# A change to a kernel

A Trainium2 kernel in raw Bass. Each change is traced through the code before it is run; then its result is given, and at the end why.

## The inputs

From the reference program:

~~~python
D_MODEL = 1024
BATCH = 1
SEQ = 1024
DEPTH = 1
D_MIX = D_MODEL
SB_HEAD_DIM = 64
D_SB = D_MIX // 2
SB_HEADS = D_SB // SB_HEAD_DIM
BLOCK_Q = 128
D_LRU = D_MIX // 4
LRU_BLOCKS = 4
LRU_BLOCK = D_LRU // LRU_BLOCKS
LRU_CONV_WIDTH = 4
LRU_C = 8.0
D_CONF = D_MIX // 4
CONF_CONV_WIDTH = 31
D_IN = 3 * D_SB + 2 * D_LRU + 2 * D_CONF
N_GROUPS = 4
EXPERTS_PER_GROUP = 8
N_EXPERTS = N_GROUPS * EXPERTS_PER_GROUP
TOP_K_FINE = 2
D_EXPERT = D_MODEL // 2
MOE_BLOCK = 256
EPS = 1e-6
DEPTH_2 = 2
GRID_W = 64
CTX_LEN = 256
DEEPNORM_ALPHA = (2 * DEPTH_2) ** 0.25
DEEPNORM_BETA = (8 * DEPTH_2) ** -0.25
LN_EPS = 1e-6
N_EVEN = (DEPTH_2 + 1) // 2
N_ODD = DEPTH_2 // 2
GLA_HEADS = 4
GLA_DK = 64
GLA_DV = 128
GLA_QK_W = GLA_HEADS * GLA_DK
GLA_V_W = GLA_HEADS * GLA_DV
GLA_GATE_RANK = 16
GLA_TAU = 16.0
GLA_CHUNK = 64
MLA_HEADS = 8
MLA_NOPE = 64
MLA_ROPE = 32
MLA_V = 64
MLA_Q_RANK = 256
MLA_KV_RANK = 128
MLA_V_W = MLA_HEADS * MLA_V
MLA_SCALE = (MLA_NOPE + MLA_ROPE) ** -0.5
def setup_inputs(seed=0):
    out = dict(first_inputs(seed))
    for name, value in second_inputs(seed + 1).items():
        if name != "x":
            out[name + "_2"] = value
    return out
def setup_inputs(seed=0):
    import zlib
    import numpy as np
    out = dict(_drawn_inputs(seed))
    spreads = {}
    factors = {'k_norm_g': 2.785,
     'lru_ba': 8.0,
     'lru_bx': 6.201,
     'conf_ln_b': 4.255,
     'conf_pw_b': 2.903,
     'ctx_2': 8.0,
     'c_ctx_2': 4.153,
     'ada_b_2': 5.148,
     'gla_b_2': 8.0,
     'gla_norm_g_2': 8.0,
     'mla_q_norm_g_2': 8.0,
     'mla_w_uq_2': 6.905,
     'mla_kv_norm_g_2': 8.0,
     'sgu_b_2': 4.841}
    for name, (base, spread) in spreads.items():
        noise = np.random.default_rng([zlib.crc32(name.encode()), seed]).standard_normal(out[name].shape)
        drawn = base * np.exp(spread * noise) if base else spread * noise
        out[name] = jnp.asarray(drawn.astype(out[name].dtype))
    for name, factor in factors.items():
        out[name] = (out[name] * factor).astype(out[name].dtype)
    return out
~~~

## The kernel

This version passes the check below. Parts that the changes do not touch are left out, as marked.

~~~python
from contextlib import ExitStack
import concourse.bass as bass
from concourse import mybir
F32 = mybir.dt.float32
F32R = mybir.dt.float32r
I32 = mybir.dt.int32
U32 = mybir.dt.uint32
ALU = mybir.AluOpType
ACT = mybir.ActivationFunctionType
AX = mybir.AxisListType.X
ADD, SUB, MUL, MAX, MIN = ALU.add, ALU.subtract, ALU.mult, ALU.max, ALU.min
EPS = 1e-6
# ... lines 13 to 16 left out
    def up(self, *key):
        self.n += self.step
        assert not Signal.settled or self.count[key] == self.n, (self.sem, key)
        self.count[key] = self.n
        return self.sem, self.step
    def at(self, *key):
        return self.sem, self.count[key] if Signal.settled else self.count.get(key, 0)
# ... lines 24 to 26 left out
    def up(self, *key):
        return self.base.up(self.stage, *key)
    def at(self, *key):
        return self.base.at(self.stage, *key)
# ... lines 31 to 42 left out
    def wait_ge(self, sem, value):
        if value > self.had.get(id(sem), 0):
            self.had[id(sem)] = value
            self.e.wait_ge(sem, value)
    def then(self, ins, sig, *key):
        ins.then_inc(*sig.up(*key))
        self.wait_ge(*sig.at(*key))
class Ring:
    def __init__(self, banks):
        self.banks, self.bank, self.before, self.empty = banks, {}, {}, {}
        self.start()
    def start(self):
        self.at, self.held = {}, {}
    def take(self, key, order):
        n = self.at.get(order, 0)
        self.at[order] = n + 1
        return self.take_bank(key, order[n % len(order)])
    def take_bank(self, key, b):
        self.bank[key] = b
        self.before[key] = self.held.get(b)
        self.held[b] = key
        return self.banks[b]
    def ps(self, *key):
        return self.banks[self.bank[key]]
# ... lines 67 to 74 left out
NT = 8
D = 1024
# ... lines 77 to 118 left out
def build(nc, A, out):
    constants_at = {}
    at = 0
# ... lines 122 to 126 left out
    NC = at
    ctx = ExitStack()
    with ctx:
        MEM = ctx.enter_context(nc.sbuf_tensor("mem", [128, 401 * K4 // 2], F32))
        mem_at = nc.sbuf_base - 401 * K4 * 2
        CS = ctx.enter_context(nc.sbuf_tensor("cst", [128, NC - 256], F32))
        SM = ctx.enter_context(nc.sbuf_tensor("small", [128, 534], F32))
        PSM = ctx.enter_context(nc.psum_tensor("psm", [128, 8, 512], F32))
        PB = Ring([PSM[:, i, :] for i in range(8)])
# ... lines 136 to 140 left out
        def load(name):
            return sig(name, 16)
        def mem(kb, shape, p=128):
            n = 1
            for s in shape:
                n *= s
            o = round(kb * K4)
            ap = MEM[0:p, o:o + n]
            if len(shape) == 2:
                ap = ap.rearrange("p (a b) -> p a b", a=shape[0])
            if len(shape) == 3:
                ap = ap.rearrange("p (a b c) -> p a b c", a=shape[0], b=shape[1])
            return ap
# ... lines 154 to 159 left out
        def cst(name):
            o, n = constants_at[name]
            return CS[:, o:o + n]
# ... lines 163 to 168 left out
        def mm(p, o, l, r, start, stop):
            return p.e.matmul(o, l, r, start=start, stop=stop, skip_group_check=True)
# ... lines 171 to 174 left out
        ALL = (0, 1, 2, 3, 4, 5, 6, 7)
        def take(p, *key, order=ALL):
            ps = PB.take(key, order)
            for count in PB.emptied(*key):
                p.wait_ge(*count)
            return ps
# ... lines 181 to 190 left out
        epsc = small(1)
        LN_EXP = "natural_log_exp_and_others"
        def rsqrt(p, o, src, n, s, *key):
            p.then(p.e.activation(o, src, ACT.Ln, scale=1.0 / n, bias=epsc[0:o.shape[0], 0:1]), s, "ln", *key)
            return p.e.activation(o, o, ACT.Exp, scale=-0.5)
        X = mem(0, [NT, D])
        W0, W1, W2 = 64, 80, 96
        TB = 184.5
        xs = A["x"][0].rearrange("(t p) d -> p t d", p=128)
        class Pieces:
# ... lines 201 to 224 left out
            def fetch(self, p, i, *first):
                kb, srcs, R, n = self.pieces[i]
                for count in first:
                    p.wait_ge(*count)
                if self.prior[i] in self.free:
                    p.wait_ge(*self.free[self.prior[i]])
                for j, (src, o, m) in enumerate(srcs):
                    p.e.dma_start(mem(kb + 8, [R, n])[:, :, o:o + m], src).then_inc(*self.loads[kb].up(self.name, i, j))
            def frees(self, i, count):
                self.free[i] = count
            def landed(self, i):
                kb, srcs, _, _ = self.pieces[i]
                return self.loads[kb].at(self.name, i, len(srcs) - 1)
            def split_scalar(self, p, i):
                kb, _, R, n = self.pieces[i]
                w = R // 2 * n
                p.wait_ge(*self.landed(i))
                for q in range(2):
                    h, _ = self.halves(kb, w, q)
                    p.e.activation(h, mem(kb + 8, [R * n])[:, w * q:w * q + w], ACT.Copy).then_inc(*self.hi_done.up(i, q))
            def split_vector(self, p, i):
                kb, _, R, n = self.pieces[i]
                w = R // 2 * n
                p.wait_ge(*self.landed(i))
                for q in range(2):
                    h, l = self.halves(kb, w, q)
                    p.wait_ge(*self.hi_done.at(i, q))
                    p.e.tensor_tensor(l, mem(kb + 8, [R * n])[:, w * q:w * q + w], h.bitcast(F32), SUB
                                      ).then_inc(*self.lo_done.up(i, q))
        slot_in = {kb: load(f"slot{kb}_in") for kb in (64, 72, 80, 88, 96, 104, 112, 128, 144, 147, 160)}
        def piece(kb, src, col, n=256):
            return kb, [(src[:, :, col:col + n], 0, n)], 8, n
        def wide(k0, k1, src, col):
# ... lines 258 to 265 stand in the diff
        bnb = small(24)
        mv = small(16)
        mvv = mv.rearrange("p (t k) -> p t k", k=2)
        rs8 = small(8)
        nb8 = small(8)
        sq8 = small(8)
        def bn_row(p, s, i, src, *key):
# ... lines 273 to 275 left out
            p.e.bn_aggr(mvv[:, i, :], b).then_inc(*s.up("mv", i, *key))
        class Turned:
            def __init__(self, name, n, get, center, dst, scale, shift, at=range(112, 144, 4)):
                self.n, self.get, self.center, self.dst, self.scale, self.shift, self.name = n, get, center, dst, scale, shift, name
                self.tmp = [mem(at[i], [D]) for i in range(n)]
                self.pe, self.act, self.dve = sig(name + "_turned"), sig(name + "_act"), sig(name + "_dve")
            def all_there(self):
# ... lines 283 to 343 stand in the diff
                    if self.shift is None:
                        o = p.e.activation(h, src, ACT.Copy, scale=self.scale[:, c:c + 1])
                    else:
                        if c % 2:
                            p.wait_ge(*self.dve.at("mod", q, c))
                        else:
                            p.then(p.e.activation(src, src, ACT.Identity, scale=self.scale[:, c:c + 1], bias=self.shift[:, c:c + 1]),
                                   self.act, "mod", q, c)
                        o = p.e.activation(h, src, ACT.Copy)
                    o.then_inc(*self.act.up("hi", q, c))
            def mod_vector(self, p, q, c, m):
# ... lines 355 to 363 stand in the diff
                        self.mod_vector(p, q, c, m)
                    p.wait_ge(*self.act.at("hi", q, c))
                    if self.shift is None:
                        o = p.e.scalar_tensor_tensor(l, src, self.scale[:, c:c + 1], h.bitcast(F32), MUL, SUB)
                    else:
# ... lines 369 to 375 stand in the diff
        rows = mem(150, [256])
        ct = small(94)
        ctv = ct.rearrange("p (j r) -> p j r", j=2)
        XRP = mem(160, [2, 1027])
        XG = mem(168.25, [2, 1024])
        UP = mem(176.25, [2, 1054])
        gw = mem(TB + 12, [4, 128])
        CSQ = [small(1), small(1)]
        CDB, CLG, CLB, CPB, LCW, LCB, LBA, LBX, LAM, ONG = 31, 32, 33, 34, 35, 39, 40, 41, 42, 43
# ... lines 385 to 395 stand in the diff
            p.e.dma_start(rows[0:31, :], A["conf_dw_w"][0]).then_inc(*columns_in.up("dw"))
            for r, nm in enumerate(("conf_dw_b", "conf_ln_g", "conf_ln_b", "conf_pw_b")):
                p.e.dma_start(rows[31 + r:32 + r, :], A[nm]).then_inc(*columns_in.up(nm))
            p.e.dma_start(rows[35:39, :], A["lru_conv_w"][0]).then_inc(*columns_in.up("cw"))
            for r, nm in enumerate(("lru_conv_b", "lru_ba", "lru_bx", "lru_lambda")):
                p.e.dma_start(rows[39 + r:40 + r, :], A[nm]).then_inc(*columns_in.up(nm))
            p.e.dma_start(rows[43:47, :], A["out_norm_g"][0].rearrange("(m n) -> m n", m=4)).then_inc(*columns_in.up("all"))
            p.e.memset(XRP[:, :, 0:3], 0.0).then_inc(*pro_pool.up("xr"))
            p.e.memset(UP[:, :, 0:30], 0.0).then_inc(*pro_pool.up("up"))
            p.then(p.e.memset(gw, 0.0), pro_pool, "gw")
            for gi, nm in enumerate(("lru_wa", "lru_wx")):
# ... lines 407 to 443 stand in the diff
        YC = mem(176.25, [2, 1024])
        w_in = A["w_in"][0].rearrange("(p c) n -> p c n", c=8)
        conf_w = [(kb, [(w_in[:, :, 2048 + 128 * j:2176 + 128 * j], 0, 128),
                        (w_in[:, :, 2304 + 128 * j:2432 + 128 * j], 128, 128)], 8, 256) for j, kb in ((0, W0), (1, W1))]
        WI = Pieces("w_in", conf_w + [piece(W0, w_in, 1536), piece(W1, w_in, 1792)] +
                    [piece((W0, W1)[q % 2], w_in, 256 * q) for q in range(4)] + wide(W2, W0, w_in, 1024), slot_in)
        in_pe, in_act, in_dve = sig("in_pe"), sig("in_act"), sig("in_dve")
# ... lines 451 to 518 stand in the diff
                        p.wait_ge(*in_pe.at("p1", j, half))
# ... lines 520 to 547 stand in the diff
                p.wait_ge(*in_pe.at("qs", 15))
# ... lines 549 to 555 stand in the diff
                p.wait_ge(*in_dve.at("qk", k - 2))
            rsqrt(p, rb[k % 2], PB.ps("qs", k), 64, in_act, "r", k).then_inc(*in_act.up("r", k))
            PB.frees(("qs", k), in_act.at("ln", "r", k))
        def project_vector(p, lru, conf):
# ... lines 560 to 574 stand in the diff
                        p.wait_ge(*in_pe.at("p1", j, half))
# ... lines 576 to 604 stand in the diff
            p.wait_ge(*in_dve.at("gk"))
            p.e.scalar_tensor_tensor(QK[:, e, 512 * half:512 * half + 512], PB.ps("qk", k), CSQ[e // 4][:, 0:1], rb[k % 2],
                                     MUL, MUL).then_inc(*in_dve.up("qk", k))
            PB.frees(("qk", k), in_dve.at("qk", k))
        la8, la8n, lt1, lt2 = small(2), small(2), small(2), small(2)
        LX = [mem(W2, [1024]), mem(W2 + 4, [1024])]
        LA, LI, LTM = mem(W2 + 8, [1024]), mem(W2 + 12, [1024]), mem(TB + 14, [512])
        def lru_tensor(p):
            yield
            yield
            for j in range(2):
# ... lines 616 to 626 stand in the diff
            p.then(p.e.activation(lt1, ctv[:, :, LAM], ACT.Abs), lru_act, "abs")
            p.then(p.e.activation(lt1, lt1, ACT.Exp, scale=-1.0), lru_act, "exp")
            p.e.activation(lt1, lt1, ACT.Ln, bias=1.0).then_inc(*lru_act.up("sp"))
            yield
            yield
            for j in range(2):
                LT = XRP[:, j, 0:1024]
                for half in range(2):
                    for g, (dst, b) in enumerate(((LA, LBA), (LI, LBX))):
                        p.wait_ge(*lru_pe.at("g", j, half, g))
                        if j:
                            p.wait_ge(*lru_dve.at("y", 0))
# ... lines 639 to 659 stand in the diff
            p.wait_ge(*lru_act.at("sp"))
            p.then(p.e.tensor_tensor(lt1, lt1, lt2, ADD), lru_dve, "sp")
            p.e.tensor_scalar(la8n, lt1, 8.0, None, MUL).then_inc(*lru_dve.up("lan"))
            p.e.tensor_scalar(la8, lt1, -8.0, None, MUL).then_inc(*lru_dve.up("la"))
            p.wait_ge(*pro_pool.at("xr"))
            for j in range(2):
                p.wait_ge(*in_dve.at("xr", 1, 1))
                p.then(p.e.tensor_scalar(LX[j], XRP[:, j, 3:1027], tap(j, LCW + 3), tap(j, LCB), MUL, ADD), lru_dve, "c3", j)
                for i in range(3):
                    o = p.e.scalar_tensor_tensor(LX[j], XRP[:, j, i:i + 1024], tap(j, LCW + i), LX[j], MUL, ADD)
                    if i < 2:
                        p.then(o, lru_dve, "c", j, i)
                o.then_inc(*lru_dve.up("x", j))
# ... lines 673 to 685 stand in the diff
                p.then(p.e.tensor_tensor(LT, LT, LI, MUL), lru_dve, "ui", j)
                p.then(p.e.tensor_tensor(LT, LT, LX[j], MUL), lru_dve, "u", j)
                yield
                p.wait_ge(*lru_act.at("a", j))
# ... lines 690 to 696 stand in the diff
        def conf_tensor(p):
            for _ in range(62):
                yield
            for half in range(2):
# ... lines 701 to 709 left out
                p.wait_ge(*conf_act.at("sq", half, 1))
# ... lines 711 to 724 left out
        def conf_scalar(p):
            for _ in range(62):
                yield
            for half in range(2):
# ... lines 729 to 731 left out
                for j in range(2):
# ... lines 733 to 735 left out
                    p.e.activation(CQ[:, j, :], CA[:, j, s0], ACT.Square).then_inc(*conf_act.up("sq", half, j))
# ... lines 737 to 739 left out
                rsqrt(p, CR, PB.ps("cs", half), 256, conf_act, "r", half).then_inc(*conf_act.up("r", half))
# ... lines 741 to 748 left out
                for j in range(2):
                    yield
                    p.wait_ge(*conf_pe.at("pw", half, j))
                    p.e.activation(YC[:, j, s0], PB.ps("cw", half, j), ACT.Identity, bias=tap(j, CPB)
                                   ).then_inc(*conf_act.up("y", half, j))
                    PB.frees(("cw", half, j), conf_act.at("y", half, j))
# ... lines 755 to 763 stand in the diff
                    d = p.e.scalar_tensor_tensor(CA[:, j, :], UP[:, j, i:i + 1024], tap(j, i), CA[:, j, :], MUL, ADD)
# ... lines 765 to 814 left out
        def attention_sync(p):
# ... lines 816 to 819 left out
            for i in range(NT):
                if i == 6:
                    p.wait_ge(*wo_dve.at(5))
                p.e.dma_start(X[:, i, :], xs[:, i, :]).then_inc(*x_in[i].up("again"))
        def steps_tensor(p):
            p.wait_ge(*at_act.at("step"))
            for i in range(NT + 1):
                if i < NT:
                    ps = take_bank(p, i % 4, "dv", i)
                    p.wait_ge(*in_dve.at("v", i))
# ... lines 830 to 851 left out
        def keys_tensor(p, s):
            hp, qt = ITEMS[s]
            n = 128 * qt + 128
            for c in range(1 + qt // 4):
                k, w = CHUNK.index((s, c)), min(512, n - 512 * c)
                if s == 0:
                    p.wait_ge(*in_dve.at("qk", 15))
# ... lines 859 to 893 left out
        def turn_left_copy(p, s):
            hp, qt = ITEMS[s]
            G = s // 2
            for b in range(1 + qt // 2):
# ... lines 898 to 901 left out
                elif G == 0:
                    p.wait_ge(*in_pe.at("v", 7))
# ... lines 904 to 1147 left out
        LT = mem(60, [512])
# ... lines 1149 to 1158 left out
            p.then(p.e.tensor_tensor(sq8, mvv[:, :, 0], mvv[:, :, 0], MUL), n2_dve, "sq")
            p.e.tensor_tensor(sq8, sq8, mvv[:, :, 1], ADD).then_inc(*n2_dve.up("ms"))
# ... lines 1161 to 1246 left out
            p.then(p.e.tensor_tensor(o, o, iota, ADD), rt_dve, "at", *key)
# ... lines 1248 to 1282 left out
            p.then(e.tensor_tensor(G1, s2, wg_, MUL), rt_dve, "g1")
# ... lines 1284 to 1303 left out
            p.then(e.tensor_scalar(OV, PO, float(CAP), None, ALU.is_ge), rt_dve, "over")
# ... lines 1305 to 1435 left out
        def turn_tensor(p, n):
            k = n % 2
            p.wait_ge(*rows_in[k].at(n))
            for q in range(2):
                ps = take_bank(p, q, "x", n, q)
                for c in range(4):
                    last = p.e.transpose(ps[:, 128 * c:128 * c + 128], XGB[k][:, 4 * q + c::8], cst("ident"))
                last.then_inc(*moe_pe.up("x", n, q))
# ... lines 1444 to 1705 left out
        for key in ("l0", "c0", "l1"):
# ... lines 1707 to 1715 left out
        HC = two_rows(64, 192, 256)
        HL = two_rows(32, 0, T)
# ... lines 1718 to 1743 left out
                p.e.tensor_scalar(SCL[key], SCL[key], 1.0, None, ADD).then_inc(*ev_dve.up("scale", key))
# ... lines 1745 to 1774 left out
        for n_, key in enumerate(plain):
# ... lines 1776 to 1817 left out
        def by_tokens_tensor(p, name, i, w, row):
            src, nrm, t0 = (HC, nC, 128 * row) if row < 2 else (HL, nL, 128 * (row - 2))
# ... lines 1820 to 1905 left out
        for src, gain, nj, chunks in ((CKV.unsqueeze(1), kvc, 1, ((0, 256), (256, 512), (768, 512))), (CQL, qnc, 2, ((0, 512), (512, 512)))):
# ... lines 1907 to 1991 left out
        def decays_scalar(p, u):
            tau, k = u // 2, u % 2
            GB, QM, KM, QE, KD, E1, E2, DC = SETS[k]
            bias = gbc[:, 2 * k + tau:2 * k + tau + 1]
# ... lines 1996 to 2019 left out
        def decays_vector(p, u):
            tau, k = u // 2, u % 2
            GB, QM, KM, QE, KD, E1, E2, DC = SETS[k]
            bias = gbc[:, 2 * k + tau:2 * k + tau + 1]
# ... lines 2024 to 2061 left out
        def gla_tensor(p):
            run(decays_tensor(p, 0), 100)
            for u, tau, k in UNITS:
# ... lines 2065 to 2080 left out
                order = state_order(k)
# ... lines 2082 to 2151 left out
        def gla_vector(p):
# ... lines 2153 to 2159 left out
            for u, tau, k in UNITS:
                DC = SETS[k][7]
                ahead = decays_vector(p, u + 1) if u < 3 else iter(())
                order = state_order(k)
# ... lines 2164 to 2166 left out
                p.e.tensor_copy(SS[:, order[0], :], PB.ps("s0", u)[:, 0:128]).then_inc(*gl_dve.up("s", u, 0))
# ... lines 2168 to 2291 left out
                p.e.activation(MV[:, i, :], PB.ps("mv", i), ACT.Copy).then_inc(*up_act.up("mv", i))
# ... lines 2293 to 2330 left out
                p.e.tensor_copy(MV[:, i, :], PB.ps("mv", i)).then_inc(*up_dve.up("mv", i))
# ... lines 2332 to 2469 left out
        class Post:
# ... lines 2471 to 2487 left out
            def split_scalar(self, p):
                self.before(p)
                y, w = self.parts
                for j in range(8):
                    p.e.activation(y.hi[j], self.tile(j), ACT.Copy).then_inc(*self.act.up("y", j))
                for j in range(8):
                    p.wait_ge(*self.w_in[j // 4].at())
                    p.e.activation(w.hi[j], self.W[:, j, :], ACT.Copy).then_inc(*self.act.up("w", j))
            def split_vector(self, p):
                self.before(p)
                y, w = self.parts
                for j in range(8):
                    p.wait_ge(*self.act.at("y", j))
                    p.e.tensor_tensor(y.lo[j], self.tile(j), y.hi[j].bitcast(F32), SUB).then_inc(*self.dve.up("y", j))
                for j in range(8):
                    p.wait_ge(*self.w_in[j // 4].at())
                    p.wait_ge(*self.act.at("w", j))
                    p.e.tensor_tensor(w.lo[j], self.W[:, j, :], w.hi[j].bitcast(F32), SUB).then_inc(*self.dve.up("w", j))
# ... lines 2506 to 2548 left out
                    p.e.scalar_tensor_tensor(nb8[:, i:i + 1], mvv[:, i, 0:1], -1.0, rs8[:, i:i + 1], MUL, MUL).then_inc(*self.dve.up("nb", i))
# ... lines 2550 to 2660 left out
        def odd_scalar(p):
# ... lines 2662 to 2697 left out
            for i in range(4):
                for part in range(2):
                    p.wait_ge(*od_pe.at("ab", i, part))
                    p.e.activation(AB.hi[2 * i + part], PB.ps("ab", i, part), ACT.Copy).then_inc(*od_act.up("ab", i, part))
                if i == 1:
                    WD.split_scalar(p, 11)
        def odd_vector(p):
# ... lines 2705 to 2714 left out
            for i in range(8):
                p.wait_ge(*od_act.at("v", i))
                for g_ in range(4):
                    n_ = 4 * i + g_
                    p.then(p.e.bn_stats(VST[:, n_, :], VT[:, i, 128 * g_:128 * g_ + 128]), od_dve, "bn", n_)
                    p.e.bn_aggr(VMV[:, n_, :], VST[:, n_, :]).then_inc(*od_dve.up("mv", n_))
                if i == 5:
                    WD.split_vector(p, 2)
            for n, (name, j0) in enumerate(CHANNELS):
# ... lines 2724 to 2730 left out
                for j, half in JH:
                    k = 2 * (j0 + j) + half
                    if name == "f" and half:
# ... lines 2734 to 2740 left out
                        p.e.tensor_tensor(FO[:, j0 + j, 1:512], FA[j], back, SUB).then_inc(*od_dve.up("f", j0 + j))
# ... lines 2742 to 2767 left out
            for i in range(4):
                for part in range(2):
                    p.wait_ge(*od_act.at("ab", i, part))
                    p.e.tensor_tensor(AB.lo[2 * i + part], PB.ps("ab", i, part), AB.hi[2 * i + part].bitcast(F32), SUB
                                      ).then_inc(*od_dve.up("ab", i, part))
# ... lines 2773 to 2782 left out
        def out_of_dft(p, g_):
# ... lines 2784 to 2788 left out
            p.e.tensor_tensor(MINUS[g_], PLUS[g_], PB.ps("dft", g_, 1), SUB).then_inc(*od_dve.up("minus", g_))
# ... lines 2790 to 2801 left out
        def out_sync(p):
            for i in range(NT):
                p.wait_ge(*post1.pool.at("x", i))
                p.e.dma_start(od[:, i, :], X[:, i, :]).then_inc(*out_done.up(i))
# ... lines 2806 to 2813 left out
        def sync(e):
# ... lines 2815 to 2826 left out
            post1.sync(p)
# ... lines 2828 to 2835 stand in the diff
            w_out_tensor(p)
# ... lines 2837 to 2850 left out
        def scalar(e):
            p = On(e)
            norm1_scalar(p)
            conf = conf_scalar(p)
# ... lines 2855 to 2867 left out
            post0.split_scalar(p)
            post0.scalar(p)
            odd_scalar(p)
            p.e.preload_act_table_set(LN_EXP)
# ... lines 2872 to 2878 stand in the diff
            attention_vector(p, conf)
# ... lines 2880 to 2935 left out
~~~

## The check

Each version is built for the chip and then run in the instruction-level simulator with its race detector on. The run must end, and the outputs must be finite and agree with the reference within bounds. A version can fail by a data race, a semaphore race, a deadlock, NaN or inf, wrong values, a read of memory that it has not written, or a refusal by the build. The simulator fills memory that was never written with NaN and refuses most reads of bytes that still belong to an earlier tile.

## Change 1, to the kernel above

~~~diff
--- before.py
+++ after.py
@@ -258,8 +258,8 @@
             return [(kb, [(src[:, 4 * q:4 * q + 4, col:col + 512], 0, 512)], 4, 512) for q, kb in enumerate((k0, k1))]
         def joined(a, b):
             return Two(a.hi + b.hi, a.lo + b.lo)
-        def proj3(p, key, w, col, src, t0, m=128, n=512):
-            ps = take(p, *key)
+        def proj3(p, key, w, col, src, t0, m=128, n=512, order=ALL):
+            ps = take(p, *key, order=order)
             for c in range(8):
                 last = mm3(p, ps[0:m, 0:n], w, src, c, slice(col, col + m), slice(t0, t0 + n), c == 0, c == 7)
             return last
@@ -283,61 +283,65 @@
                 return self.dve.at("lo", (self.n + 3) // 4 - 1, 7)
             def half_there(self, q):
                 return self.dve.at("lo", q, 7)
-            def stats_vector(self, p, arrived):
-                n = self.n
-                for i in range(n):
+            def part(self, q):
+                return range(self.n) if q is None else range(4 * q, min(4 * q + 4, self.n))
+            def stats_vector(self, p, arrived, q=None):
+                for i in self.part(q):
                     for count in arrived(i):
                         p.wait_ge(*count)
                     bn_row(p, self.dve, i, self.get(i))
-                p.wait_ge(*self.dve.at("mv", n - 1))
+                self.mean_square_vector(p, q)
+            def mean_square_vector(self, p, q=None):
+                a, b = self.part(q)[0], self.part(q)[-1] + 1
+                p.wait_ge(*self.dve.at("mv", b - 1))
                 if not self.center:
-                    p.then(p.e.tensor_tensor(sq8[:, 0:n], mvv[:, 0:n, 0], mvv[:, 0:n, 0], MUL), self.dve, "sq")
-                    p.e.tensor_tensor(sq8[:, 0:n], sq8[:, 0:n], mvv[:, 0:n, 1], ADD).then_inc(*self.dve.up("ms"))
-            def stats_scalar(self, p):
-                n = self.n
+                    p.then(p.e.tensor_tensor(sq8[:, a:b], mvv[:, a:b, 0], mvv[:, a:b, 0], MUL), self.dve, "sq", q)
+                    p.e.tensor_tensor(sq8[:, a:b], sq8[:, a:b], mvv[:, a:b, 1], ADD).then_inc(*self.dve.up("ms", q))
+            def stats_scalar(self, p, q=None):
+                a, b = self.part(q)[0], self.part(q)[-1] + 1
                 if not self.center:
-                    p.wait_ge(*self.dve.at("ms"))
-                    src = sq8[:, 0:n]
+                    p.wait_ge(*self.dve.at("ms", q))
+                    src = sq8[:, a:b]
                 else:
-                    p.wait_ge(*self.dve.at("mv", n - 1))
-                    src = mvv[:, 0:n, 1]
-                rsqrt(p, rs8[:, 0:n], src, 1, self.act, "rs").then_inc(*self.act.up("rs"))
-            def center_vector(self, p):
-                n = self.n
-                p.wait_ge(*self.act.at("rs"))
-                p.e.scalar_tensor_tensor(nb8[:, 0:n], mvv[:, 0:n, 0], -1.0, rs8[:, 0:n], MUL, MUL).then_inc(*self.dve.up("nb"))
-            def norm_vector(self, p):
+                    p.wait_ge(*self.dve.at("mv", b - 1))
+                    src = mvv[:, a:b, 1]
+                rsqrt(p, rs8[:, a:b], src, 1, self.act, "rs", q).then_inc(*self.act.up("rs", q))
+            def center_vector(self, p, q=None):
+                a, b = self.part(q)[0], self.part(q)[-1] + 1
+                p.wait_ge(*self.act.at("rs", q))
+                p.e.scalar_tensor_tensor(nb8[:, a:b], mvv[:, a:b, 0], -1.0, rs8[:, a:b], MUL, MUL).then_inc(*self.dve.up("nb", q))
+            def norm_vector(self, p, q=None):
                 if self.center:
-                    p.wait_ge(*self.dve.at("nb"))
-                p.wait_ge(*self.act.at("rs"))
-                for i in range(1, self.n, 2):
+                    p.wait_ge(*self.dve.at("nb", q))
+                p.wait_ge(*self.act.at("rs", q))
+                for i in self.part(q)[1::2]:
                     if self.center:
                         o = p.e.tensor_scalar(self.tmp[i], self.get(i), rs8[:, i:i + 1], nb8[:, i:i + 1], MUL, ADD)
                     else:
                         o = p.e.tensor_scalar(self.tmp[i], self.get(i), rs8[:, i:i + 1], None, MUL)
                     o.then_inc(*self.dve.up("norm", i))
-            def norm_scalar(self, p):
+            def norm_scalar(self, p, q=None):
                 if self.center:
-                    p.wait_ge(*self.dve.at("nb"))
-                p.wait_ge(*self.act.at("rs"))
-                for i in range(0, self.n, 2):
+                    p.wait_ge(*self.dve.at("nb", q))
+                p.wait_ge(*self.act.at("rs", q))
+                for i in self.part(q)[0::2]:
                     if self.center:
                         o = p.e.activation(self.tmp[i], self.get(i), ACT.Identity, scale=rs8[:, i:i + 1], bias=nb8[:, i:i + 1])
                     else:
                         o = p.e.activation(self.tmp[i], self.get(i), ACT.Copy, scale=rs8[:, i:i + 1])
                     o.then_inc(*self.act.up("norm", i))
-            def blocks(self):
-                return [(q, c, min(4, self.n - 4 * q)) for q in range((self.n + 3) // 4) for c in range(8)]
-            def turn_tensor(self, p):
-                for q, c, m in self.blocks():
+            def blocks(self, half=None):
+                return [(q, c, min(4, self.n - 4 * q)) for q in range((self.n + 3) // 4) for c in range(8) if half in (None, q)]
+            def turn_tensor(self, p, half=None):
+                for q, c, m in self.blocks(half):
                     ps = take(p, self.name, q, c)
                     for j in range(m):
                         i = 4 * q + j
                         p.wait_ge(*(self.dve if i % 2 else self.act).at("norm", i))
                         last = p.e.transpose(ps[:, 128 * j:128 * j + 128], self.tmp[i][:, c::8], cst("ident"))
                     last.then_inc(*self.pe.up(q, c))
-            def split_scalar(self, p):
-                for q, c, m in self.blocks():
+            def split_scalar(self, p, half=None):
+                for q, c, m in self.blocks(half):
                     s_ = slice(512 * q, 512 * q + 128 * m)
                     src, h = PB.ps(self.name, q, c)[:, 0:128 * m], self.dst.hi[c][:, s_]
                     p.wait_ge(*self.pe.at(q, c))
@@ -355,9 +359,9 @@
                 src = PB.ps(self.name, q, c)[:, 0:128 * m]
                 p.wait_ge(*self.pe.at(q, c))
                 p.e.tensor_scalar(src, src, self.scale[:, c:c + 1], self.shift[:, c:c + 1], MUL, ADD).then_inc(*self.dve.up("mod", q, c))
-            def split_vector(self, p):
-                p.wait_ge(*self.dve.at("norm", self.n // 2 * 2 - 1))
-                for q, c, m in self.blocks():
+            def split_vector(self, p, half=None):
+                p.wait_ge(*self.dve.at("norm", self.part(half)[-1] // 2 * 2 + 1 if self.n > 1 else 0))
+                for q, c, m in self.blocks(half):
                     s_ = slice(512 * q, 512 * q + 128 * m)
                     src, h, l = PB.ps(self.name, q, c)[:, 0:128 * m], self.dst.hi[c][:, s_], self.dst.lo[c][:, s_]
                     if self.shift is not None and c % 2:
@@ -369,7 +373,7 @@
                         o = p.e.tensor_tensor(l, src, h.bitcast(F32), SUB)
                     o.then_inc(*self.dve.up("lo", q, c))
                     PB.frees((self.name, q, c), self.dve.at("lo", q, c))
-        consts_in, columns_in, gates_in = load("consts_in"), load("columns_in"), load("gates_in")
+        consts_in, columns_in, gates_in, g1_in = load("consts_in"), load("columns_in"), load("gates_in"), load("g1_in")
         x_in = [load(f"x{i}_in") for i in range(NT)]
         pro_pe, pro_act, pro_dve, pro_pool = sig("pro_pe"), sig("pro_act"), sig("pro_dve"), sig("pro_pool")
         g1, gq, gk = small(8), small(1), small(1)
@@ -385,11 +389,13 @@
         def tap(j, r):
             return ctv[:, j, r:r + 1]
         def prologue_sync(p):
-            p.e.dma_start(CS[:, :], A["k_small"][:, 0:NC - 256]).then_inc(*consts_in.up())
             for i in range(NT):
-                p.e.dma_start(X[:, i, :], xs[:, i, :]).then_inc(*x_in[i].up("x"))
+                p.e.dma_start(XIN[i], xs[:, i, :]).then_inc(*x_in[i].up("x"))
+                if i == 3:
+                    p.e.dma_start(CS[:, :], A["k_small"][:, 0:NC - 256]).then_inc(*consts_in.up())
+                    WI.fetch(p, 0)
         def prologue_pool(p):
-            p.e.dma_start(g1, A["norm1_g"][0].rearrange("(p c) -> p c", c=8)).then_inc(*columns_in.up("g1"))
+            p.e.dma_start(g1, A["norm1_g"][0].rearrange("(p c) -> p c", c=8)).then_inc(*g1_in.up())
             for g, nm in ((gq, "q_norm_g"), (gk, "k_norm_g")):
                 for h in range(2):
                     p.e.dma_start(g[64 * h:64 * h + 64, :], A[nm][0].rearrange("(p c) -> p c", c=1)).then_inc(*columns_in.up(nm, h))
@@ -407,37 +413,45 @@
                 for n in range(4):
                     q = 64 * (n % 2)
                     p.e.dma_start(gw[q:q + 64, 2 * gi + n // 2, q:q + 64], A[nm][0][n]).then_inc(*gates_in.up(gi, n))
-        def prologue_tensor(p):
-            p.wait_ge(*consts_in.at())
+        def rows_tensor(p):
             p.wait_ge(*columns_in.at("all"))
             ps = take(p, "rows")
             for j in range(2):
                 last = p.e.transpose(ps[:, 47 * j:47 * j + 47], rows[0:47, 128 * j:128 * j + 128], cst("ident")[0:47, 0:47])
             last.then_inc(*pro_pe.up("rows"))
-        def prologue_vector(p):
-            p.e.memset(epsc, EPS).then_inc(*pro_dve.up("eps"))
+        def rows_vector(p):
             p.wait_ge(*pro_pe.at("rows"))
             p.e.tensor_copy(ct, PB.ps("rows")[:, 0:94]).then_inc(*pro_dve.up("ct"))
             PB.frees(("rows",), pro_dve.at("ct"))
         HT2 = two_rows(32, 0, T)
-        n1 = Turned("norm1", NT, lambda i: X[:, i, :], False, HT2, g1, None)
+        XIN = [mem(112 + 4 * i, [D]) for i in range(NT)]
+        n1 = Turned("norm1", NT, lambda i: XIN[i], False, HT2, g1, None)
         def norm1_scalar(p):
             p.e.preload_act_table_set(LN_EXP)
             p.wait_ge(*pro_dve.at("eps"))
-            p.wait_ge(*columns_in.at("all"))
-            n1.stats_scalar(p)
-            n1.norm_scalar(p)
-            n1.split_scalar(p)
+            n1.stats_scalar(p, 0)
+            n1.norm_scalar(p, 0)
+            WI.split_scalar(p, 0)
+            p.wait_ge(*g1_in.at())
+            n1.split_scalar(p, 0)
+            WI.split_scalar(p, 1)
+            n1.stats_scalar(p, 1)
+            n1.norm_scalar(p, 1)
         def norm1_vector(p):
-            n1.stats_vector(p, lambda i: [x_in[i].at("x")])
-            n1.norm_vector(p)
-            p.wait_ge(*columns_in.at("all"))
-            n1.split_vector(p)
+            p.e.memset(epsc, EPS).then_inc(*pro_dve.up("eps"))
+            n1.stats_vector(p, lambda i: [x_in[i].at("x")], 0)
+            n1.norm_vector(p, 0)
+            WI.split_vector(p, 0)
+            p.wait_ge(*g1_in.at())
+            n1.split_vector(p, 0)
+            n1.stats_vector(p, lambda i: [x_in[i].at("x")], 1)
+            WI.split_vector(p, 1)
+            n1.norm_vector(p, 1)
         QK = mem(112, [8, T])
         VH = [rounded(TB + 2 * i, 512) for i in range(NT)]
         VL = [rounded(80 + 2 * i, 512) for i in range(NT)]
         sigb = [mem(TB, [512]), mem(TB + 2, [512])]
-        sqb = [mem(TB + 4, [512]), mem(TB + 6, [512])]
+        sqb = [mem(TB + 4, [512]), mem(TB + 6, [512]), *sigb]
         rb = [mem(TB + 8, [512]), mem(TB + 10, [512])]
         XR0 = mem(160, [1024])
         YB = XG
@@ -451,68 +465,76 @@
         lru_pe, lru_act, lru_dve = sig("lru_pe"), sig("lru_act"), sig("lru_dve")
         conf_pe, conf_act, conf_dve, pw_in = sig("conf_pe"), sig("conf_act"), sig("conf_dve"), load("pw_in")
         QKT = [(e, half) for e in range(8) for half in range(2)]
-        CU = [(j, half) for j in range(2) for half in range(2)]
+        CU = [(j, half) for half in range(2) for j in range(2)]
+        QB, SB_, GB_, VB = (0, 1, 2, 3, 4), (5,), (6,), (0, 1, 2, 3, 4, 5, 6)
         def run(steps, n=1):
             for _ in range(n):
                 next(steps, None)
         def project_sync(p):
-            for i in range(8):
+            for i in range(1, 8):
                 WI.fetch(p, i)
             WI.fetch(p, 8, lru_dve.at("y", 1), lru_pe.at("g", 1, 1, 1))
             WI.fetch(p, 9)
         def project_tensor(p, lru, conf):
-            for j, half in CU:
+            n1.turn_tensor(p, 0)
+            for k, (j, half) in enumerate(CU):
+                if k == 1:
+                    n1.turn_tensor(p, 1)
+                    rows_tensor(p)
                 p.wait_ge(*WI.lo_done.at(j, 1))
                 p.wait_ge(*n1.half_there(half))
                 proj3(p, ("cg", j, half), WI.two[j], 128, HT2, 512 * half).then_inc(*in_pe.up("cg", j, half))
                 proj3(p, ("cv", j, half), WI.two[j], 0, HT2, 512 * half).then_inc(*in_pe.up("cv", j, half))
                 WI.frees(j, in_pe.at("cv", j, half))
+                run(conf, 6 * (k == 3))
             for j in range(4):
                 p.wait_ge(*WI.lo_done.at(2 + j // 2, 1))
                 for half in range(2):
                     proj3(p, ("p1", j, half), WI.two[2 + j // 2], 128 * (j % 2), HT2, 512 * half).then_inc(*in_pe.up("p1", j, half))
-                    run(conf, 2)
+                    run(conf, 4 if j < 2 else 2)
+                    run(lru, j == 3)
                 if j % 2:
                     WI.frees(2 + j // 2, in_pe.at("p1", j, 1))
             for k, (e, half) in enumerate(QKT):
                 p.wait_ge(*WI.lo_done.at(4 + e // 2, 1))
-                proj3(p, ("qk", k), WI.two[4 + e // 2], 128 * (e % 2), HT2, 512 * half).then_inc(*in_pe.up("qk", k))
-                if k:
-                    qk_tail_tensor(p, k - 1)
-                for n in (2, 1):
-                    run(conf, n)
+                proj3(p, ("qk", k), WI.two[4 + e // 2], 128 * (e % 2), HT2, 512 * half, order=QB).then_inc(*in_pe.up("qk", k))
+                if k >= 2:
+                    qk_tail_tensor(p, k - 2)
+                for _ in range(2):
+                    run(conf)
                     run(lru)
                 if e % 2 and half:
-                    if e == 3:
-                        run(lru, 100)
                     WI.frees(4 + e // 2, in_pe.at("qk", k))
-            qk_tail_tensor(p, 15)
-            run(lru, 100)
+            for k in (14, 15):
+                qk_tail_tensor(p, k)
             w = joined(WI.two[8], WI.two[9])
             for q in range(2):
                 p.wait_ge(*WI.lo_done.at(8 + q, 1))
             for i in range(NT):
-                ps = take(p, "v", i)
+                ps = take(p, "v", i, order=VB)
                 for c in range(8):
                     last = mm3(p, ps[:, :], HT2, w, c, slice(128 * i, 128 * i + 128), slice(0, 512), c == 0, c == 7)
                 last.then_inc(*in_pe.up("v", i))
-                run(conf, 6)
+                run(conf, 4)
             WI.frees(8, in_pe.at("v", 7))
             WI.frees(9, in_pe.at("v", 7))
         def qk_tail_tensor(p, k):
-            ps = take(p, "qs", k)
+            ps = take(p, "qs", k, order=SB_)
             p.wait_ge(*in_act.at("sq", k))
-            mm(p, ps[:, :], cst("bd64"), sqb[k % 2], True, True).then_inc(*in_pe.up("qs", k))
+            mm(p, ps[:, :], cst("bd64"), sqb[k % 4], True, True).then_inc(*in_pe.up("qs", k))
+        SPLIT_AT = {1: 5, 5: 6, 9: 7, 14: 9, 15: 8}
         def project_scalar(p, lru, conf):
-            WI.split_scalar(p, 0)
             for k, (j, half) in enumerate(CU):
+                if k == 1:
+                    n1.split_scalar(p, 1)
                 p.wait_ge(*in_pe.at("cg", j, half))
                 if k >= 2:
                     p.wait_ge(*in_dve.at("up", k - 2))
                 p.e.activation(sigb[k % 2], PB.ps("cg", j, half), ACT.Sigmoid).then_inc(*in_act.up("sg", k))
                 PB.frees(("cg", j, half), in_act.at("sg", k))
-                if half == 0:
-                    WI.split_scalar(p, 1 + j)
+                if k >= 2:
+                    WI.split_scalar(p, k)
+                run(conf, 6 * (k == 3))
             for j in range(4):
                 for half in range(2):
                     if j >= 2:
@@ -520,28 +542,25 @@
                         p.e.activation(XG[:, j - 2, 512 * half:512 * half + 512], PB.ps("p1", j, half), ACT.Gelu_apprx_tanh
                                        ).then_inc(*in_act.up("xg", j - 2, half))
                         PB.frees(("p1", j, half), in_act.at("xg", j - 2, half))
-                    run(conf, 2)
-                if j % 2 == 0:
-                    WI.split_scalar(p, 3 + j // 2)
+                    run(conf, 4 if j < 2 else 2)
+                    run(lru, j == 3)
+                if j == 2:
+                    WI.split_scalar(p, 4)
             p.e.preload_act_table_set(LN_EXP)
             for k, (e, half) in enumerate(QKT):
                 p.wait_ge(*in_pe.at("qk", k))
+                if k >= 4:
+                    p.wait_ge(*in_pe.at("qs", k - 4))
+                p.e.activation(sqb[k % 4], PB.ps("qk", k), ACT.Square).then_inc(*in_act.up("sq", k))
                 if k >= 2:
-                    p.wait_ge(*in_pe.at("qs", k - 2))
-                p.e.activation(sqb[k % 2], PB.ps("qk", k), ACT.Square).then_inc(*in_act.up("sq", k))
-                if k:
-                    qk_tail_scalar(p, k - 1)
-                for n in (2, 1):
-                    run(conf, n)
+                    qk_tail_scalar(p, k - 2)
+                for _ in range(2):
+                    run(conf)
                     run(lru)
-                if half:
-                    if e % 2 == 0:
-                        WI.split_scalar(p, 5 + e // 2)
-                    elif e == 3:
-                        run(lru, 100)
-            qk_tail_scalar(p, 15)
-            run(lru, 100)
-            WI.split_scalar(p, 9)
+                if k in SPLIT_AT:
+                    WI.split_scalar(p, SPLIT_AT[k])
+            for k in (14, 15):
+                qk_tail_scalar(p, k)
             for i in range(NT):
                 p.wait_ge(*in_pe.at("v", i))
                 p.wait_ge(*in_dve.at("qk", 15))
@@ -549,7 +568,7 @@
                 p.wait_ge(*lru_dve.at("y", 1))
                 p.wait_ge(*lru_pe.at("g", 1, 1, 1))
                 p.e.activation(VH[i], PB.ps("v", i), ACT.Copy).then_inc(*in_act.up("v", i))
-                run(conf, 6)
+                run(conf, 4)
         def qk_tail_scalar(p, k):
             p.wait_ge(*in_pe.at("qs", k))
             if k >= 2:
@@ -560,15 +579,18 @@
             p.wait_ge(*columns_in.at("all"))
             p.e.tensor_scalar(CSQ[0], gq, 0.125, None, MUL).then_inc(*in_dve.up("gq"))
             p.e.tensor_scalar(CSQ[1], gk, 1.0, None, MUL).then_inc(*in_dve.up("gk"))
-            WI.split_vector(p, 0)
             for k, (j, half) in enumerate(CU):
+                if k == 1:
+                    n1.split_vector(p, 1)
+                    rows_vector(p)
                 p.wait_ge(*in_pe.at("cv", j, half))
                 p.wait_ge(*in_act.at("sg", k))
                 p.e.tensor_tensor(UP[:, j, 30 + 512 * half:542 + 512 * half], PB.ps("cv", j, half), sigb[k % 2], MUL
                                   ).then_inc(*in_dve.up("up", k))
                 PB.frees(("cv", j, half), in_dve.at("up", k))
-                if half == 0:
-                    WI.split_vector(p, 1 + j)
+                if k >= 2:
+                    WI.split_vector(p, k)
+                run(conf, 6 * (k == 3))
             for j in range(4):
                 for half in range(2):
                     if j < 2:
@@ -576,29 +598,26 @@
                         p.e.tensor_copy(XRP[:, j, 3 + 512 * half:515 + 512 * half], PB.ps("p1", j, half)
                                         ).then_inc(*in_dve.up("xr", j, half))
                         PB.frees(("p1", j, half), in_dve.at("xr", j, half))
-                    run(conf, 2)
-                if j % 2 == 0:
-                    WI.split_vector(p, 3 + j // 2)
+                    run(conf, 4 if j < 2 else 2)
+                    run(lru, j == 3)
+                if j == 2:
+                    WI.split_vector(p, 4)
             for k, (e, half) in enumerate(QKT):
-                if k:
-                    qk_tail_vector(p, k - 1)
-                for n in (2, 1):
-                    run(conf, n)
+                if k >= 2:
+                    qk_tail_vector(p, k - 2)
+                for _ in range(2):
+                    run(conf)
                     run(lru)
-                if half:
-                    if e % 2 == 0:
-                        WI.split_vector(p, 5 + e // 2)
-                    elif e == 3:
-                        run(lru, 100)
-            qk_tail_vector(p, 15)
-            run(lru, 100)
-            WI.split_vector(p, 9)
+                if k in SPLIT_AT:
+                    WI.split_vector(p, SPLIT_AT[k])
+            for k in (14, 15):
+                qk_tail_vector(p, k)
             for i in range(NT):
                 p.wait_ge(*in_act.at("v", i))
                 p.wait_ge(*in_pe.at("qk", 15))
                 p.e.tensor_tensor(VL[i], PB.ps("v", i), VH[i].bitcast(F32), SUB).then_inc(*in_dve.up("v", i))
                 PB.frees(("v", i), in_dve.at("v", i))
-                run(conf, 6)
+                run(conf, 4)
         def qk_tail_vector(p, k):
             e, half = QKT[k]
             p.wait_ge(*in_act.at("r", k))
@@ -616,11 +635,12 @@
                 p.wait_ge(*gates_in.at(1, 3))
                 for half in range(2):
                     for g in range(2):
-                        ps = take(p, "lg", j, half, g)
+                        ps = take(p, "lg", j, half, g, order=GB_)
                         p.wait_ge(*lru_dve.at("x", j))
                         mm(p, ps[:, :], gw[:, 2 * g + j, :], LX[j][:, 512 * half:512 * half + 512], True, True
                            ).then_inc(*lru_pe.up("g", j, half, g))
-                for _ in range(6):
+                        yield
+                for _ in range(8):
                     yield
         def lru_scalar(p):
             p.wait_ge(*pro_dve.at("ct"))
@@ -639,21 +659,26 @@
                         p.e.activation(dst[:, 512 * half:512 * half + 512], PB.ps("lg", j, half, g), ACT.Sigmoid, bias=tap(j, b)
                                        ).then_inc(*lru_act.up("g", j, half, g))
                         PB.frees(("lg", j, half, g), lru_act.at("g", j, half, g))
+                        yield
                 p.wait_ge(*lru_act.at("g", j, 1, 1))
                 p.wait_ge(*lru_dve.at("la"))
                 p.wait_ge(*lru_dve.at("x", 1))
                 p.then(p.e.activation(LT, LA, ACT.Tanh, scale=la8n[:, j:j + 1]), lru_act, "tanh", j)
+                p.e.preload_act_table_set(LN_EXP)
                 p.e.activation(LA, LA, ACT.Exp, scale=la8[:, j:j + 1]).then_inc(*lru_act.up("a", j))
-                p.e.preload_act_table_set(LN_EXP)
-                yield
-                yield
+                yield
+                for half in range(2):
+                    t = LT[:, 512 * half:512 * half + 512]
+                    if half or j:
+                        p.wait_ge(*lru_dve.at("one", *((j, 0) if half else (0, 1))))
+                    p.then(p.e.activation(LTM, t, ACT.Ln, bias=1.0), lru_act, "1+t", j, half)
+                    p.e.activation(t, t, ACT.Ln, scale=2.0).then_inc(*lru_act.up("2t", j, half))
+                    yield
                 yield
                 p.wait_ge(*lru_dve.at("one", j, 1))
-                p.e.activation(LT, LT, ACT.Sqrt).then_inc(*lru_act.up("root", j))
-                p.e.preload_act_table_set(LN_EXP)
-                yield
-                yield
-                yield
+                p.e.activation(LT, LT, ACT.Exp, scale=0.5).then_inc(*lru_act.up("root", j))
+                for _ in range(4):
+                    yield
         def lru_vector(p):
             p.wait_ge(*pro_dve.at("ct"))
             p.then(p.e.tensor_scalar(lt2, ctv[:, :, LAM], -1.0, 0.0, MUL, MAX), lru_dve, "neg")
@@ -673,13 +698,12 @@
                 yield
             for j in range(2):
                 LT = XRP[:, j, 0:1024]
-                yield
+                for _ in range(5):
+                    yield
                 for half in range(2):
                     s0 = slice(512 * half, 512 * half + 512)
-                    p.wait_ge(*lru_act.at("tanh", j))
-                    p.then(p.e.tensor_scalar(LTM, LT[:, s0], 1.0, None, ADD), lru_dve, "plus", j, half)
-                    p.then(p.e.reciprocal(LTM, LTM), lru_dve, "over", j, half)
-                    p.e.scalar_tensor_tensor(LT[:, s0], LT[:, s0], 2.0, LTM, MUL, MUL).then_inc(*lru_dve.up("one", j, half))
+                    p.wait_ge(*lru_act.at("2t", j, half))
+                    p.e.tensor_tensor(LT[:, s0], LT[:, s0], LTM, SUB).then_inc(*lru_dve.up("one", j, half))
                     yield
                 yield
                 p.wait_ge(*lru_act.at("root", j))
@@ -690,7 +714,8 @@
                 p.then(p.e.tensor_tensor_scan(LI, LA, LT, 0.0, MUL, ADD), lru_dve, "h", j)
                 p.wait_ge(*in_act.at("xg", 1, 1))
                 p.e.tensor_tensor(YB[:, j, :], LI, XG[:, j, :], MUL).then_inc(*lru_dve.up("y", j))
-                yield
+                for _ in range(3):
+                    yield
         CA, CQ, CR = mem(144, [2, 1024]), mem(152, [2, 512]), mem(156, [512])
         pw = mem(158, [2, 256])
         AZ = (7,)
@@ -755,9 +780,9 @@
                     yield
         def conf_vector(p):
             p.wait_ge(*pro_pool.at("up"))
-            p.wait_ge(*in_dve.at("up", 3))
             p.wait_ge(*n1.pe.at(1, 7))
             for j in range(2):
+                p.wait_ge(*in_dve.at("up", 2 + j))
                 p.then(p.e.tensor_scalar(CA[:, j, :], UP[:, j, 30:1054], tap(j, 30), tap(j, CDB), MUL, ADD), conf_dve, "c", j, 30)
                 for i in range(30):
                     yield
@@ -2828,8 +2853,7 @@
             out_sync(p)
         def tensor(e):
             p = On(e)
-            prologue_tensor(p)
-            n1.turn_tensor(p)
+            p.wait_ge(*consts_in.at())
             conf = conf_tensor(p)
             project_tensor(p, lru_tensor(p), conf)
             attention_tensor(p, conf)
@@ -2872,7 +2896,6 @@
             post1.scalar(p)
         def vector(e):
             p = On(e)
-            prologue_vector(p)
             norm1_vector(p)
             conf = conf_vector(p)
             project_vector(p, lru_vector(p), conf)
~~~

### Trace

1. Hunks in order.
- `proj3` gains `order`.
- `Turned` gets `part(q)`, per-half keys for `sq`, `ms`, `rs`, `nb`, and half arguments on its turn and split methods.
- `g1_in` is a new semaphore.
- `prologue_sync` loads `XIN` (112 to 144 KB) and fetches piece 0. `g1` moves to `g1_in`. The rows transpose moves.
- `norm1_*` is split by halves. `sqb` becomes four buffers, including `sigb`.
- `CU` is reordered. Banks are divided: `QB` 0-4, `SB_` 5, `GB_` 6, `VB` 0-6.
- The qk tail lags by two, and `SPLIT_AT` is new.
- lru generators are re-paced, and sqrt becomes Ln/Ln/subtract/Exp through `LTM`. `conf_vector` waits `("up", 2 + j)`.

2. In-place norm: `XIN[i]` equals `tmp[i]` (both 112+4i). Can Scalar overwrite a row still being read by `bn_stats`? `stats_scalar` waits `ms, q`, raised by Vector after `mv` of the half's last row. Odd rows are written by Vector after `rs, q`, which follows that same `ms`. `rs8[:, a:b]` is waited under key `q` on both engines. No overlap remains.

3. `HT2.lo` lies at 0 to 32 KB, where x used to arrive. Nothing loads X there before `"again"`. The waits ahead of that reload are in left-out lines, and the diff does not touch them.

4. The norm wait in `split_vector`: n=8, None gives 7//2*2+1=7; half 0 gives 3; n=2 gives 1. Each key is raised by `norm_vector`.

5. Start order. Scalar: stats 0, norm 0, split piece 0, n1 split 0, split piece 1, stats 1, norm 1. Vector: eps, stats 0, norm 0, split piece 0, n1 split 0, stats 1, split piece 1, norm 1. Vector's piece 1 needs `hi_done(1,q)`, issued by Scalar before its wait on `ms, 1`. Scalar's `ms, 1` comes from Vector before piece 1. There is no cycle. `epsc` is written first on Vector and Scalar still waits `eps`.

6. Reads of `g1` and columns: both n1 splits follow `g1_in.at()`. `gq` and `gk` follow `columns_in.at("all")` in `project_vector`. `ct` is read by lru after `pro_dve.at("ct")`. `conf_vector` reads it after waiting `up 2`, raised by Vector after `rows_vector`. `CA` (144-152) covers `rows` (150-151), but Vector has waited `pro_pe rows` by then.

7. Banks under ALL: turn 0 takes 0-7; cg/cv k=0 take 0,1; turn 1 takes 2-7,0,1; rows 2; k=1 3,4; k=2 5,6; k=3 7,0; p1 takes 1-7,0. Turn 1 at c=6,7 needs cg/cv 0 released; Scalar and Vector release them in their k=0 trip, before `n1.split_*(p, 1)`. Rows needs (1,0), released by Vector's split 1. All of these can proceed.

8. The new CU order is (0,0),(1,0),(0,1),(1,1). Piece 2 reuses slot 64 after `cv(0,1)`, the k=2 product. Scalar and Vector split piece 2 at the end of k=2, after PE can have run it. Piece 3 waits `cv(1,1)` and is split at k=3. `up 2` completes j=0 and `up 3` completes j=1, so conf reads written halves.

9. qk banks: qk k sits in k%5. At k=5 it needs `in_dve qk 0`, issued in Vector's trip 2, which needs Scalar's tail 0 (trip 2) and PE's tail 0 (trip 2). The single bank 5: PE tail k runs in trip k+2 and needs Scalar's `ln r k-1`, from its trip k+1, which needs qk k+1. That is already issued.

10. `sqb[2]`, `sqb[3]` are `sigb`. Is Scalar's Square at k=2 ordered after Vector's read for `up 2`? PE waits `lo_done.at(4, 1)`, raised by Vector after up 3, before qk 0, and Scalar waits `in_pe qk k`. VectorE is strict FIFO per the Trainium skill's TensorE page, and the increment sits on the later instruction. At k=4 and above, `in_pe.at("qs", k - 4)` guards reuse. `VH` waits qs 15 and qk 15.

11. lru steps, two in p1 at j=3 and then two per k (numbers 2k+3, 2k+4):
- PE: gates at 3-6 and 15-18.
- Scalar: sigmoids 3-6, tanh/exp 7, logs 8 and 9, root 11; for j=1, 15-18, 19, 20-21, 23.
- Vector: x at 1,2; subtract 8,9; products 11; scan and y 12; for j=1, 20,21,23,24.
Bank 6 is freed by each Scalar sigmoid in the same step as its PE product, before the next take. Scalar's step 15 wants `y 0`, made at 12.

12. `LTM` reuse: (0,1) waits `one(0,0)`; (1,0) waits `one(0,1)`; (1,1) waits `one(1,0)`. `then` finishes the first log before `t` is overwritten. Vector waits `2t`, which follows it. The root waits `one(j,1)`. Algebra: exp(0.5(ln 2t - ln(1+t))) is sqrt(2t/(1+t)), the earlier formula. Could t be 0? It is the tanh of a sigmoid times a positive softplus multiple; that would need an underflow. Ordinary gates do not reach it.

13. Does removing `run(lru, 100)` block a fetch? Piece 8 waits `y 1` (step 24, k=10) and `g(1,1,1)` (step 18, k=7). Piece 9 also waits piece 6, freed at k=11. Splits 9 and 8 come at k=14 and 15. Both engines use the order 9 then 8, and PE waits both counts. Piece 5 (k=1) needs p1(3,1), piece 6 (k=5) needs qk 3, piece 7 (k=9) needs qk 7; PE first wants them at k=4, 8, 12. No deadlock.

14. Slots: piece 8 covers 96-112, over LX, LA and LI; y 1 follows the Scalar readers through `a` and `root`. `VL` (80-96) waits qk 15, the last reader of piece 7. `QK` (112-144) is written after `in_act r`, hence after PE's transposes.

15. conf calls: 6+16+8+32=62 before v, then 32, equal on all three engines. The first real conf_tensor step (63) lands in v trip 0. Bank 7 is outside `VB`; p1(3,0) has released it. After v, 94 calls are used instead of 112; whether any conf step is left for attention is in left-out lines, so that stays open.

16. Legality: the new lru operations are SBUF/SBUF forms (Ln with bias 1.0, Ln with a scale, Exp with a scale, subtract). Table sets change at Scalar activations of known functions and at the preloads of `LN_EXP`. `LN_EXP` precedes the Exp and the logs.

17. No fault follows from the printed lines. The riskiest new access is Scalar's Square into `sigb` as `sqb[2]`, closed by `p.wait_ge(*WI.lo_done.at(4 + e // 2, 1))` on PE ahead of `in_pe qk`. The residual risk is the shifted conf steps in left-out attention code. The forecast is that the version passes.

Verdict before the run: it passes the check (chance of passing: 82 in 100).

### Result

The version passed the check. It also gave the right result on a Trainium2 chip.

## Why change 1 passed

A near version deadlocked:

~~~text
DeadlockException: Deadlock detected!
simulate(): machine quiescent with 18 timeline(s) still parked — deadlock:
  Core 0: DVE waits for PE, PE waits for DVE.
  The program has branches, so an instruction said to be still to come may never run.
  Core 0: DVE is stuck at I-15314 (TensorCopy, kernel.py:424): pro_pe (Sem123) is 0 and must be >= 1. PE I-296 (Matmult, kernel.py:420) would add 1, but comes 6 instructions af
~~~

From that version to this one:

~~~diff
--- before.py
+++ after.py
@@ -448,5 +448,4 @@
             WI.split_vector(p, 1)
             n1.norm_vector(p, 1)
-            rows_vector(p)
         QK = mem(112, [8, T])
         VH = [rounded(TB + 2 * i, 512) for i in range(NT)]
@@ -584,4 +583,5 @@
                 if k == 1:
                     n1.split_vector(p, 1)
+                    rows_vector(p)
                 p.wait_ge(*in_pe.at("cv", j, half))
                 p.wait_ge(*in_act.at("sg", k))
~~~

The easiest place to break is the start, where Vector's in-order queue must release banks before it waits for the rows transpose. PE runs `rows_tensor(p)` only after `n1.turn_tensor(p, 1)`. In the order `ALL`, turn 0 takes banks 0-7, `cg`/`cv` of k = 0 take 0 and 1, and turn 1 takes 2-7, 0, 1. Its last block therefore needs bank 1, released by `PB.frees(("cv", j, half), in_dve.at("up", k))` at k = 0. Rows then takes bank 2, held by turn 1's first block and released by Vector's `n1.split_vector(p, 1)`. The passing version calls `rows_vector(p)` under `k == 1`, after both releases.

The near version called it at the end of `norm1_vector`, before both. Its message has DVE at the TensorCopy with `pro_pe` at 0, and PE's I-296, a Matmult, still to come. That is `rows_vector` waiting for the last rows transpose. The text breaks off before naming PE's own wait; likely it is bank 1 for turn 1's last block, the first wait in PE's order that Vector can no longer satisfy. The deciding rule is in the code: `take` waits for the bank's earlier holder, and each queue runs in program order.

The trace in hindsight. The forecast was right. Step 7 decided it: turn 1's last two blocks need banks 0 and 1 back from `cg`/`cv` 0, and rows needs bank 2 from "(1,0), released by Vector's split 1". Of these, banks 1 and 2 are the releases that the near version's Vector queue could not reach; bank 0 is released by Scalar. Recounted: rows is the 19th take under `ALL`, hence bank 2; conf calls are 6+16+8+32 = 62 before v and 94 after; `y 1` falls in lru step 24, k = 10. Step 3 rested on the left-out `two_rows` for the place of `HT2.lo`. Step 12's remark on an underflow of the tanh was a guess; no wrong value appeared. The pass shows no fault in the conf pacing that step 15 left open.

To carry over. When a transpose and its copy-out move into an interleaved pipeline on a shared bank ring, number the takes and check that the copying engine issues, before its wait, every bank release of its own that the producer's queue needs up to that transpose.
